# A change to a kernel

A Trainium2 kernel in raw Bass. Each change is traced through the code before it is run; then its result is given, and at the end why.

## The inputs

From the reference program:

~~~python
D_MODEL = 1024
BATCH = 1
SEQ = 512
DEPTH = 1
GRID_W = 64
CTX_LEN = 256
NA_HEADS = 8
NA_HEAD_DIM = 64
NA_WIDTH = NA_HEADS * NA_HEAD_DIM
NA_KH = 8
NA_KW = 16
NA_QB_W = 16
NA_KB_W = NA_QB_W + NA_KW
NA_NCB = GRID_W // NA_QB_W
HG_HEADS = 4
HG_DK = 128
HG_WIDTH = HG_HEADS * HG_DK
HG_CHUNK = 64
MIX_WIDTH = NA_WIDTH + HG_WIDTH
IN_COLS = 3 * NA_WIDTH + 5 * HG_WIDTH
PEER_HEADS = 8
PEER_NKEYS = 128
PEER_EXPERTS = PEER_NKEYS * PEER_NKEYS
PEER_TOPK = 16
PEER_DQ = 256
PEER_BLOCK = 128
N_MOD = 6
EPS = 1e-6
DEPTH_2 = 2
BLOCK = 128
RET_HEADS = 4
RET_DIM = 128
SB_HEADS = 8
SB_DIM = 64
DIFF_HEADS = 8
DIFF_DIM = 64
REL_BUCKETS = 32
REL_MAX_DIST = 128
D_FF = 2816
CONV_W = 3
ALPHA = (2 * DEPTH_2) ** 0.25
BETA = (8 * DEPTH_2) ** -0.25
LN_EPS = 1e-5
ROPE_BASE = 10000.0
RET_W = RET_HEADS * RET_DIM
SB_W = SB_HEADS * SB_DIM
EVEN_IN = 4 * RET_W + 3 * SB_W
EVEN_SPLITS = [RET_W, 2 * RET_W, 3 * RET_W, 4 * RET_W, 4 * RET_W + SB_W, 4 * RET_W + 2 * SB_W]
def setup_inputs(seed=0):
    out = dict(first_inputs(seed))
    for name, value in second_inputs(seed + 1).items():
        if name != "x":
            out[name + "_2"] = value
    return out
def setup_inputs(seed=0):
    import zlib
    import numpy as np
    out = dict(_drawn_inputs(seed))
    spreads = {}
    factors = {'b_mod': 4.555,
     'norm1': 4.495,
     'norm2': 13.128,
     'na_rpb': 8.0,
     'hg_lb': 4.556,
     'hg_norm': 5.717,
     'lam_q1_2': 8.0,
     'lam_k1_2': 8.0,
     'lam_q2_2': 42.44,
     'lam_k2_2': 33.528,
     'subln_g_2': 27.516,
     'conv_b_2': 6.339}
    for name, (base, spread) in spreads.items():
        noise = np.random.default_rng([zlib.crc32(name.encode()), seed]).standard_normal(out[name].shape)
        drawn = base * np.exp(spread * noise) if base else spread * noise
        out[name] = jnp.asarray(drawn.astype(out[name].dtype))
    for name, factor in factors.items():
        out[name] = (out[name] * factor).astype(out[name].dtype)
    return out
~~~

## The kernel

This version passes the check below. Parts that the changes do not touch are left out, as marked.

~~~python
from contextlib import ExitStack
import concourse.bass as bass
import numpy as np
from concourse import mybir
F32 = mybir.dt.float32
F32R = mybir.dt.float32r
U32 = mybir.dt.uint32
U8 = mybir.dt.uint8
ALU = mybir.AluOpType
ACT = mybir.ActivationFunctionType
AX = mybir.AxisListType
P = 128
# ... lines 13 to 16 left out
GRID_W, ROWS = 64, 8
NA_HEADS, NA_KH, NA_KW, QB, KB = 8, 8, 16, 16, 32
NCB = GRID_W // QB
KC0 = [min(max(QB * b - NA_KW // 2, 0), GRID_W - KB) for b in range(NCB)]
DR, DC = 2 * NA_KH - 1, 2 * NA_KW - 1
BIAS_W = KB + QB
HG_HEADS, HG_UNIT = 4, 128
PEER_HEADS, NKEYS, TOPK = 8, 128, 16
# ... lines 25 to 31 left out
LAM_INIT = 0.8 - 0.6 * float(np.exp(-0.3 * 1))
# ... lines 33 to 36 left out
BLK = 8
NSLOT = 4
NROW = 8
PARTS = [(0, 0, SLOTS // 2), (0, SLOTS // 2, SLOTS)] + [(j, 0, SLOTS) for j in range(1, TT)]
EXP_AT = [24, 88] + [SLOTS * j + 56 for j in range(1, TT - 1)]
COPY_ROWS = 256
COPIES = 2 * NKEYS * NKEYS // COPY_ROWS
SECTIONS = [("mod1", 16), ("q", 4), ("k", 4), ("v", 4), ("hq", 4), ("zf", 4), ("zb", 4), ("i", 4), ("g", 4),
            ("mod2", 24), ("mod3", 8), ("out", 8), ("wq", 16),
            ("rq", 4), ("rk", 4), ("rg", 4), ("sq", 4), ("sk", 4), ("rv", 4), ("sv", 4), ("out_e", 8),
            ("up0", 2 * FT), ("down0", FT),
            ("dq", 8), ("dk", 8), ("dv", 8), ("out_o", 8), ("up1", 2 * FT), ("down1", FT)]
FIRST, NCHUNK = {}, 0
for _name, _n in SECTIONS:
    FIRST[_name] = NCHUNK
# ... lines 52 to 61 stand in the diff
SPLIT_FROM, _n = {}, 0
for _name, _tiles in [("h1", KT), ("hc", KT), ("mix1", KT), ("h2", KT), ("x2", KT), ("mix2", KT), ("x3", KT), ("x4", KT),
                      ("mix3", KT), ("x5", KT)]:
    SPLIT_FROM[_name] = _n
    _n += _tiles
NORM_FROM = {name: KT * j for j, name in enumerate(("h1", "hc", "h2", "x2", "x3", "x4", "x5", "out"))}
PARAMS = [("norm1", KT), ("norm2", KT), ("norm_f", KT), ("b_mod", 48), ("hg_lb", 16), ("hg_norm", HG_HEADS),
          ("conv_w", 2 * 3 * 2 * FT), ("conv_b", 2 * 2 * FT), ("ln1_g", 2 * KT), ("ln1_b", 2 * KT),
          ("ln2_g", 2 * KT), ("ln2_b", 2 * KT), ("sub_g", 1), ("lam", 4), ("cc", 2 * KT),
          ("eps", 1), ("ln_eps", 1), ("one", 1), ("iota", TOPK), ("na_mask", NCB * KB)]
PCOL, NPAR = {}, 0
for _name, _n in PARAMS:
    PCOL[_name] = (NPAR, _n)
    NPAR += _n
def build(nc, t):
    ctx = ExitStack()
    place = {}
    with ctx:
# ... lines 80 to 95 left out
        PAR = sb("PAR", [P, NPAR])
        IDN, ONES = sb("IDN", [P, P]), sb("ONES", [P, P])
        IDN_R = sb("IDN_R", [P, P], F32R)
        MOD = sb("MOD", [P, 48, 2])
# ... lines 100 to 107 left out
        def bank(b, a=0, n=512):
            return PS[:, b * 512 + a:b * 512 + a + n]
# ... lines 110 to 145 left out
        QT = ar(0, 2048).rearrange("p (a b) -> p a b", a=4)
        KL = ar(2048, 2048).rearrange("p (a b) -> p a b", a=4)
        KC = ar(4096, 1024).rearrange("p (a b) -> p a b", a=4)
        V = ar(5120, 5120).rearrange("p (a b) -> p a b", a=10)
        HQ = ar(10240, 2048)
        Z = [ar(12288, 3072), ar(15360, 3072)]
# ... lines 152 to 155 left out
        MIX = ar(23552, 4096).rearrange("p (a b) -> p a b", a=8)
# ... lines 157 to 172 left out
            x1, x2 = (src.rearrange("p (n x) s -> p x n s", x=2)[:, x] for x in range(2))
            y1, y2 = (dst.rearrange("p (n x) s -> p x n s", x=2)[:, x] for x in range(2))
            cos, sin = (c.unsqueeze(1).to_broadcast([P, 2, S]) for c in (COS, SIN))
            ta, tb = (tmp[:, 1024 * j:1024 * j + 1024].rearrange("p (n s) -> p n s", n=2) for j in range(2))
            for y, c1, c2, op in ((y1, cos, sin, ALU.subtract), (y2, sin, cos, ALU.add)):
                eng.tensor_tensor(ta, x1, c1, ALU.mult)
                steps.done(eng.tensor_tensor(tb, x2, c2, ALU.mult))
                steps.wait()
                steps.done(eng.tensor_tensor(y, ta, tb, op))
                steps.wait()
        def unit(d, j, h):
            n = [4, 5, 0, 1, 2, 3][j] if d == 0 else [5, 4, 3, 2, 1, 0][j]
            return (TT * h + n if n < TT else 4 * TT + 2 * h + n - TT), n
        def slot(d, j):
            return (TT - 1 if d == 0 else 0) if j == 0 else unit(d, j + 1, 0)[1]
# ... lines 188 to 196 stand in the diff
        SS = [x.rearrange("p (h n v) -> p h n v", h=HG_HEADS, n=TT) for x in (XCF, HCF)]
        EB = [SMALL[:, 128 + 24 * d:152 + 24 * d] for d in range(2)]
        LB, OML = SMALL[:, 176:184], SMALL[:, 184:192]
        HT = ar(0, 4096).rearrange("p (a b) -> p a b", a=TT)
        KEYS = ar(4096, 2048).rearrange("p (a b) -> p a b", a=16)
        Q2 = ar(6144, 2048).rearrange("p (a b) -> p a b", a=4)
        SCALL = ar(16384, 2048 * TT).rearrange("p (t a b) -> p t a b", t=TT, a=16)
        SC = [SCALL[:, j] for j in range(TT)]
        SC2 = ar(24576, 2048).rearrange("p (a b) -> p a b", a=16)
        V16 = ar(26624, 256).rearrange("p (a b) -> p a b", a=16)
        I16 = ar(26880, 256).bitcast(U32).rearrange("p (a b) -> p a b", a=16)
        I16F = ar(27136, 256)
        TOP = ar(27392, 128).rearrange("p (a b) -> p a b", a=8)
        POS, POSH, POSL = (ar(27520 + 128 * j, 128).bitcast(U32) for j in range(3))
# ... lines 211 to 217 left out
        WEIGHT = HCF[:, 1152:1664]
        NDIAG = 8
        DIAG = HCF[:, 128:128 + NDIAG * P].rearrange("p (a b) -> p a b", a=NDIAG)
        PO = HLF.rearrange("p (a b) -> p a b", a=TT)
# ... lines 222 to 226 left out
        SDEC = NP_
        RO = EW[:, 0:2048].rearrange("p (a b) -> p a b", a=4)
        RSQ = HLF[:, 0:2048].rearrange("p (a b) -> p a b", a=4)
        RST = HLF[:, 2048:4096].rearrange("p (a b) -> p a b", a=4)
        SBL, SBP, SBA = [HLF[:, 0:SBW], EW[:, 0:SBW]], [HLF[:, SBW:2 * SBW], EW[:, SBW:2 * SBW]], HLF[:, 2 * SBW:3 * SBW]
# ... lines 232 to 242 left out
        DP = [[x[:, a + 512 * r:a + 512 * r + 512] for r in range(2)] for x, a in ((HLF, 0), (HLF, 1024), (AR, 16384))]
        DWT = [HLF[:, 2048 + 512 * j:2560 + 512 * j] for j in range(2)]
        DNM, DRS, DRI = SMALL[:, 0:64], SMALL[:, 64:128], SMALL[:, 128:192]
# ... lines 246 to 262 left out
        na = {k: sem(f"na_{k}") for k in ("bias", "s", "max", "exp", "p", "t", "pt", "av", "o", "inv")}
# ... lines 264 to 269 left out
        pk_s, pk_sc, pk_top, pk_exp, pk_idx = (sem(f"pk_{k}") for k in ("s", "sc", "top", "exp", "idx"))
        uv_copied, uv_copied_late = sem("peer_uv_copied"), sem("peer_uv_copied_late")
# ... lines 272 to 276 left out
        rt = {k: sem(f"rt_{k}") for k in ("s", "d", "av", "o", "sum", "dev", "sq", "var", "root")}
# ... lines 278 to 281 left out
        df = {k: sem(f"df_{k}") for k in ("lam", "lams", "lame", "late", "s", "max", "exp", "w", "t", "wt", "av", "o",
                                          "squares", "root", "scaled", "scaled_last", "turned")}
        dv_evac = sem("dv_evacuated")
        def copy_rows(eng, i, done):
            rows, x = slice(COPY_ROWS * (i // 2), COPY_ROWS * (i // 2 + 1)), i % 2
            eng.dma_start(PEER_UV[rows, D * x:D * x + D], t[("peer_u", "peer_v")[x]][rows]).then_inc(done, 16)
        nc_block = ctx.enter_context(nc.Block())
        @nc_block.sync
        def _(sp):
# ... lines 291 to 293 left out
            sp.dma_start(IDN[:], t["ident"]).then_inc(s_in, 16)
            sp.dma_start(ONES[:], t["ones"]).then_inc(s_in, 16)
            for c in range(FIRST["rq"]):
# ... lines 297 to 299 left out
                for i in COPIES_AFTER.get(c, ()):
                    copy_rows(sp, i, uv_copied)
            with sp.Fori(FIRST["rq"] // NSLOT, NCHUNK // NSLOT) as g:
                for j in range(NSLOT):
                    sp.wait_ge(chunk_used, g * NSLOT + (j - NSLOT + 1))
                    sp.dma_start(RING[:, j, :], t["wstream"][g * NSLOT + j]).then_inc(w_landed[j], 16)
            sp.wait_ge(phase, 4 * 17)
            sp.dma_start(t["out"], XL[:]).then_inc(s_out, 16)
            sp.wait_ge(s_out, 16)
        @nc_block.gpsimd
        def _(pool):
            steps = Steps(pool, pool_step)
            pool.dma_start(BT, t["na_bias"]).then_inc(s_bt, 16)
            barrier(pool, 1)
# ... lines 314 to 326 stand in the diff
            pool.tensor_copy(HM, XCF).then_inc(masks_ready, 1)
            barrier(pool, 3)
            for d in range(2):
                s = hg[d]
                pool.memset(AT[d], 0.0).then_inc(s["at"], 1)
                after(pool, s, "ready", 1, 1)
                for y in range(14):
                    m, half = 1 << (y // 2), y % 2
                    if y >= 2:
                        after(pool, s, "qk", y - 1, 14)
                    bv = B[:, 1024 * half:1024 * half + 1024].rearrange("p (n m) -> p n m", m=2 * m)
                    ev = EW[:, 1024 * half:1024 * half + 1024].rearrange("p (n m) -> p n m", m=2 * m)
                    lo, hi = slice(0, m), slice(m, 2 * m)
                    n = 512 // m
                    qs, ks, ref = (hi, lo, bv[:, :, m - 1:m]) if d == 0 else (lo, hi, bv[:, :, m:m + 1])
                    ref = ref.to_broadcast([P, n, m])
                    pool.tensor_tensor(ev[:, :, qs], bv[:, :, qs], ref, ALU.subtract)
                    pool.tensor_tensor(ev[:, :, ks], ref, bv[:, :, ks], ALU.subtract).then_inc(s["d"], 1)
                after(pool, s, "qk", 14, 14)
                bu, last = B.rearrange("p (u s) -> p u s", u=24), (P - 1 if d == 0 else 0)
                pool.tensor_tensor(EW.rearrange("p (u s) -> p u s", u=24),
                                   bu[:, :, last:last + 1].to_broadcast([P, 24, P]), bu,
                                   ALU.subtract).then_inc(s["d"], 1)
                barrier(pool, 4 + d)
# ... lines 351 to 358 stand in the diff
                pool.wait_ge(pk_idx, i + 1)
                for j in range(lo, hi):
                    n = SLOTS * tt + j
                    if n >= NROW:
                        pool.wait_ge(row_used, n - NROW + 1)
                    pool.indirect_dma_start(ROWS_UV[n % NROW], None, PEER_UV,
                                            bass.IndirectOffsetOnAxis(ap=IDX[:, n:n + 1], axis=0)
                                            ).then_inc(row_landed[n % NROW], 16)
            barrier(pool, 8)
            for dst, name in ((COS, "cos"), (SIN, "sin"), (ar(19456, 2048), "decay"), (ar(21504, 512), "sb_masks")):
                pool.dma_start(dst, t[name]).then_inc(s_even, 16)
            barrier(pool, 9)
            pool.wait_ge(proj[1], 8)
            pool.wait_ge(s_even, 64)
            rotary(pool, steps, RK, RKR, HCF)
# ... lines 374 to 386 left out
        def _(pe):
# ... lines 388 to 391 left out
            def tile(xs, k, cols=slice(None)):
# ... lines 393 to 427 left out
            def token_tiles(c, stationary, first, free, base):
                if free is not None:
                    pe.wait_ge(free, base)
                for j in range(4):
                    pe.wait_ge(w_split, nth_split(c + j) + 1)
                    for i, (xs, cols) in enumerate(stationary):
# ... lines 434 to 439 left out
            def token_columns(n):
                return slice(P * n, P * n + P)
# ... lines 442 to 469 left out
            def keep_clock(b, n):
                for _ in range(n):
                    pe.matmul(bank(b), IDN_R[:], eyes, start=True, stop=True)
# ... lines 473 to 481 left out
            keep_clock(6, 16)
# ... lines 483 to 488 left out
            b = tiles(FIRST["hq"], 4, H1S, "h1", main, free, b)
            pe.wait_ge(free, b - 4)
            for i in range(10):
                pe.wait_ge(free, b - 2)
                src, n = (VW, i) if i < 8 else (VC, i - 8)
                for a in range(4):
                    mm = pe.transpose(bank(b % 3, P * a, P), src[:, a, token_columns(n)], IDN[:])
                mm.then_inc(v_turned, 1)
                b += 1
            for name in ("zf", "zb"):
                b = tiles(FIRST[name], 4, H1S, "h1", main, free, b, HCS, side)
            b = token_tiles(FIRST["i"], [(H1S, token_columns(n)) for n in range(4)]
                            + [(HCS, token_columns(n)) for n in range(2)], 0, free, b)
            pe.wait_ge(free, b)
# ... lines 503 to 546 stand in the diff
                for _ in range(n):
                    i = next(made)
                    modulation(FIRST["mod2"], [i])
            for d in range(2):
                s = hg[d]
                modulate(6)
                after(pe, s, "ready", 1, 1)
                for x in range(16):
                    half = x % 2
                    if x >= 2:
                        after(pe, s, "p", x - 1, 16)
                        after(pe, s, "qk", x - 1, 14)
                    for u in range(8):
                        a = (8 * half + u) * P
                        lhs, rhs = (Z[d], HQ) if x < 2 else (QK, QK)
                        mm = pe.matmul(PS[:, a:a + P], lhs[:, a:a + P], rhs[:, a:a + P], start=True, stop=True)
# ... lines 563 to 565 left out
                keep_clock(6, 24)
                after(pe, s, "kd", 1, 1)
                after(pe, s, "p", 16, 16)
                for b in range(6):
                    for j in range(4):
                        a = 512 * b + P * j
                        mm = pe.transpose(PS[:, a:a + P], EW[:, a:a + P], IDN[:])
# ... lines 573 to 590 left out
            for h in range(HG_HEADS):
                pe.wait_ge(ho["sq"], h + 1)
                pe.matmul(bank((4, 5, 6, 0)[h]), ONES[:], HLF[:, 2048 + 512 * h:2560 + 512 * h], start=True,
# ... lines 594 to 596 left out
            keep_clock(1, 24)
            tiles(FIRST["out"], KT, MIXS, "mix1", main, n2, follow=rms(n2))
            passing(pe, 7)
            keep_clock(5, 22)
            def turn_tokens(i):
                tt, half = divmod(i, 2)
                if i >= 3:
                    pe.wait_ge(ht_evac, i - 2)
                for j in range(4):
                    mm = pe.transpose(bank(3 + i % 3, P * j, P), HL[:, 4 * half + j, P * tt:P * tt + P], IDN[:])
# ... lines 607 to 632 left out
            for k in range(KT):
                if k >= 3:
                    after(pe, nf, "res", k - 2, KT)
                for tt in range(TT):
                    mm = pe.transpose(bank(k % 3, P * tt, P), PO[:, tt, P * k:P * k + P], IDN[:])
# ... lines 638 to 641 left out
            keep_clock(5, 13)
# ... lines 643 to 648 left out
            keep_clock(7, 8)
            barrier(pe, 10)
            def rt_scores(i):
                h, j = divmod(i, TT)
                r = slice(64 * (h % 2), 64 * (h % 2) + 64)
# ... lines 654 to 660 left out
            def rt_values(i):
                h, j = divmod(i, TT)
# ... lines 663 to 665 left out
                pe.matmul(bank(3 + h % 2, P * j, S - P * j), RV[:, j, P * h:P * h + P], SDEC[i % 3][:, 0:S - P * j],
                          start=(j == 0), stop=(j == TT - 1), skip_group_check=True).then_inc(rt["av"], 1)
# ... lines 668 to 679 left out
            keep_clock(0, 12)
            barrier(pe, 11)
            def sb_scores(h):
                if h >= 2:
                    pe.wait_ge(st["a"], h - 1)
                r, a, b = slice(64 * (h % 2), 64 * (h % 2) + 64), h // 2, 3 * (h % 2)
                for j in range(4):
                    pe.matmul(bank(b, P * j, P), SBK[r, a, P * j:P * j + P], SBQ[r, a, P * j:P * j + P],
                              start=(j == 0), stop=True, skip_group_check=True)
                for j, bb, at in ((0, b + 1, 0), (1, b + 2, 0), (2, b + 2, 256)):
                    mm = pe.matmul(bank(bb, at, S - P * (j + 1)), SBK[r, a, P * j:P * j + P],
                                   SBQ[r, a, P * (j + 1):S], start=(at == 0), stop=True, skip_group_check=True)
                mm.then_inc(st["z"], 1)
            def sb_weights(h):
# ... lines 694 to 697 left out
                def add(bb, at, n, lhs, a):
                    for x in SBS[h % 2]:
                        mm = pe.matmul(bank(b + bb, at, n), lhs, x[:, a:a + n], start=False, stop=True,
                                       skip_group_check=True)
                    return mm
                pe.matmul(bank(b, 0, 512), IDN_R[:], npast.unsqueeze(1).to_broadcast([P, 4, P]), start=False, stop=True,
                          skip_group_check=True)
# ... lines 705 to 713 left out
            def sb_values(h):
# ... lines 715 to 717 left out
                r = slice(64 * (h % 2), 64 * (h % 2) + 64)
                for n, (j, at, a, w) in enumerate(((0, 0, 0, 128), (0, 128, 512, 384), (1, 128, 128, 128),
                                                   (1, 256, 896, 256), (2, 256, 256, 128), (2, 384, 1152, 128),
                                                   (3, 384, 384, 128))):
                    mm = pe.matmul(bank(6 + h % 2, at, w)[r, :], SV[:, j, 64 * h:64 * h + 64], SBA[:, a:a + w],
                                   start=(n == 0), stop=(n == 6), skip_group_check=True)
                mm.then_inc(st["o"], 1)
            sb_scores(0)
            for h in range(SB_HEADS):
                if h + 1 < SB_HEADS:
                    sb_scores(h + 1)
                if h == 0:
                    keep_clock(7, 18)
# ... lines 731 to 735 left out
            keep_clock(5, 28)
# ... lines 737 to 739 left out
            keep_clock(5, 15)
            def ffn(l):
# ... lines 742 to 754 left out
                keep_clock(5, 14)
# ... lines 756 to 783 left out
            keep_clock(5, 15)
# ... lines 785 to 791 left out
            keep_clock(4, 8)
# ... lines 793 to 797 left out
            def df_scores(i):
                h, ib = divmod(i, TT)
                n = P * (ib + 1)
                if i >= 2:
                    pe.wait_ge(df["exp"], 2 * i - 2)
                if ib == 0 and h >= DLATE:
                    pe.wait_ge(df["late"], h - DLATE + 1)
                q, k = slice(P * ib, P * ib + P), slice(0, n)
                to = [bank(2 * (i % 2) + x, 0, n) for x in range(2)]
                for x in range(2):
                    for m, y in enumerate(STRIPS):
                        pe.matmul(to[x], IDN_R[:], y[h // 4][:, h % 4, S - n:S], start=(m == 0), stop=False)
                for a, b, last in ((DQH[:, h], DKH[h], False), (DQH[:, h], DKL[:, h], False), (DQL[:, h], DKH[h], True)):
                    for x in range(2):
                        r = slice(64 * x, 64 * x + 64)
                        mm = pe.matmul(to[x], a[r, q], b[r, k], start=False, stop=last)
                mm.then_inc(df["s"], 1)
            def df_turn(i):
# ... lines 816 to 818 left out
                for j in range(i % TT + 1):
                    mm = pe.transpose(bank(4 + i % 2, P * j, P), DP[i % 3][0][:, P * j:P * j + P], IDN[:])
                mm.then_inc(df["t"], 1)
            def df_values(i):
                h, ib = divmod(i, TT)
# ... lines 824 to 831 left out
                mm.then_inc(df["av"], 1)
            for i in range(n_df + 3):
                if i < n_df:
                    df_scores(i)
                if i < 3:
                    keep_clock(6, 6)
# ... lines 838 to 841 left out
            def turn_head(h):
# ... lines 843 to 850 left out
                for ib in range(TT):
                    mm = pe.transpose(bank(3 + h % 3, P * ib, P), DO[:, h, P * ib:P * ib + P], IDN[:])
                mm.then_inc(df["turned"], 1)
            keep_clock(0, 6)
            for h in range(2):
                turn_head(h)
            keep_clock(0, 8)
# ... lines 858 to 860 left out
            keep_clock(5, 15)
# ... lines 862 to 864 left out
        def _(act):
# ... lines 866 to 868 left out
            def root(out, src, scale, eps):
                steps.done(act.activation(out, src, ACT.Ln, scale=scale, bias=par(eps)))
                steps.wait()
                return act.activation(out, out, ACT.Exp, scale=-0.5)
# ... lines 873 to 880 left out
            def scale(s, gain, shift, to):
                for k in range(KT):
                    after(act, s, "scaled", k + 1, KT)
                    act.activation(to[:, k, :], HL[:, k, :], ACT.Identity, scale=gain(k), bias=shift(k)).then_inc(norm_out, 1)
# ... lines 885 to 903 left out
            for k in range(KT):
                act.wait_ge(ctx_scaled, k + 1)
                act.activation(HC[:, k, :], HC[:, k, :], ACT.Identity, scale=A1[:, k, 1:2],
                               bias=MOD[:, k, 1:2]).then_inc(norm_out, 1)
# ... lines 908 to 912 left out
            for i in range(4):
                chunk(FIRST["q"] + i)
                done(act.activation(QT[:, i, :].rearrange("p (b r c) -> p r b c", b=NCB, r=ROWS),
                                    bank(b % 3).rearrange("p (r b c) -> p r b c", r=ROWS, b=NCB), ACT.Copy,
                                    scale=0.125))
                b += 1
            for i in range(4):
                chunk(FIRST["k"] + i)
                act.activation(KL[:, i, :], bank(b % 3), ACT.Copy)
                done(act.activation(KC[:, i, :], bank(3 + b % 3, 0, C), ACT.Copy))
                b += 1
            for i in range(4):
                chunk(FIRST["v"] + i)
                for w in range(NCB):
                    act.activation(VW[:, i, 2 * P * w:2 * P * w + 2 * P].rearrange("p (r j) -> p r j", r=ROWS),
                                   bank(b % 3).rearrange("p (r w) -> p r w", r=ROWS)[:, :, KC0[w]:KC0[w] + KB], ACT.Copy)
                done(act.activation(VC[:, i, :], bank(3 + b % 3, 0, C), ACT.Copy))
# ... lines 930 to 934 left out
            for i in range(10):
                act.wait_ge(v_turned, i + 1)
                done(act.activation(V[:, i, :], bank(b % 3), ACT.Copy))
                b += 1
            for d, name in enumerate(("zf", "zb")):
                for i in range(4):
                    chunk(FIRST[name] + i)
                    act.activation(Z[d][:, 512 * i:512 * i + 512], bank(b % 3), ACT.Sigmoid)
                    done(act.activation(Z[d][:, 2048 + C * i:2048 + C * i + C], bank(3 + b % 3, 0, C), ACT.Sigmoid))
                    b += 1
            chunk(FIRST["i"] + 3)
            for i in range(6):
                done(act.activation(IV[:, i, :], bank(i), ACT.Copy))
                b += 1
            for i in range(4):
                chunk(FIRST["g"] + i)
# ... lines 951 to 969 stand in the diff
                if d == 0:
                    act.wait_ge(lb_ready, 1)
                    act.activation(LB, LB, ACT.Sigmoid).then_inc(lb_ready, 1)
                after(act, s, "f", 1, 1)
                act.activation(EW, EW, ACT.Ln).then_inc(s["lf"], 1)
                after(act, s, "ready", 1, 1)
                act.activation(QE[d], B[:, 0:2048], ACT.Exp).then_inc(s["qe"], 1)
                last = P - 1 if d == 0 else 0
                act.activation(EB[d].unsqueeze(2), B.rearrange("p (u s) -> p u s", u=24)[:, :, last:last + 1],
                               ACT.Exp).then_inc(s["qe"], 1)
                for y in range(14):
                    after(act, s, "d", y + 1, 15)
                    e = EW[:, 1024 * (y % 2):1024 * (y % 2) + 1024]
                    act.activation(e, e, ACT.Exp).then_inc(s["e"], 1)
                after(act, s, "d", 15, 15)
                act.activation(EW, EW, ACT.Exp).then_inc(s["e"], 1)
                for b in range(6):
                    after(act, s, "kt", b + 1, 6)
                    act.activation(Z[d][:, 512 * b:512 * b + 512], bank(b), ACT.Copy).then_inc(s["kz"], 1)
                barrier(act, 4 + d)
            act.preload_act_table_set(LN_EXP)
            for h in range(HG_HEADS):
                act.wait_ge(ho["o"], h + 1)
                act.activation(HLF[:, 512 * h:512 * h + 512], bank(h), ACT.Copy)
                act.activation(HLF[:, 2048 + 512 * h:2560 + 512 * h], bank(h), ACT.Square).then_inc(ho["sq"], 1)
# ... lines 995 to 1000 left out
            for i in range(16 + 2):
                if i < 16:
# ... lines 1003 to 1005 left out
                    act.activation(Q2[:, i % 4, :], bank(i % 3), ACT.Copy).then_inc(wq_evac, 1)
                if i >= 2:
                    q = i - 2
                    if q < 2 * TT:
                        tt, half = divmod(q, 2)
                        act.wait_ge(ht_full, q + 1)
                        act.activation(HT[:, tt, 512 * half:512 * half + 512], bank(3 + q % 3), ACT.Copy).then_inc(ht_evac, 1)
                    act.wait_ge(pk_s, q + 1)
                    act.activation(SCALL[:, :, q, :], bank(6 + q % 2).rearrange("p (t b) -> p t b", t=TT),
                                   ACT.Copy).then_inc(pk_sc, 1)
            def top_exp(i):
                lo, hi = PARTS[i][1:]
                act.wait_ge(pk_top, i + 1)
                act.activation(EXPV[:, lo:hi], EXPV[:, lo:hi], ACT.Exp).then_inc(pk_exp, 1)
            top_exp(0)
            for tt in range(TT):
                for j in range(0, SLOTS, 2):
# ... lines 1023 to 1025 left out
                    for i, (tile_of, lo, hi) in enumerate(PARTS):
# ... lines 1027 to 1031 left out
                    for x in range(2):
                        act.activation(WEIGHT[:, n + x:n + x + 1], GA[:, n + x:n + x + 1], ACT.Copy,
                                       scale=GATE[:, n + x:n + x + 1]).then_inc(weight_ready, 1)
                    for x in range(2):
# ... lines 1036 to 1038 left out
                        act.activation(DIAG[:, (n + x) % NDIAG, :], IDN[:], ACT.Copy,
                                       scale=WEIGHT[:, n + x:n + x + 1]).then_inc(diag_ready, 1)
                act.wait_ge(row_used, SLOTS * (tt + 1))
                for x in range(2):
                    act.activation(PO[:, tt, 512 * x:512 * x + 512], bank(2 * (tt % 2) + x), ACT.Copy).then_inc(po_evac, 1)
# ... lines 1044 to 1048 left out
            for name, dst, func, by in (("rq", RQ, ACT.Copy, 1.0), ("rk", RK, ACT.Copy, 1.0), ("rg", RG, ACT.Silu, 1.0),
                                        ("sq", SBQ, ACT.Copy, 0.125), ("sk", SBK, ACT.Copy, 1.0)):
# ... lines 1051 to 1054 left out
            for name, dst, first in (("rv", RV, 4), ("sv", SV, 0)):
                chunk(FIRST[name] + 3)
                for i in range(TT):
                    act.activation(dst[:, i, :], bank(first + i), ACT.Copy).then_inc(free, 1)
            barrier(act, 10)
            act.preload_act_table_set(LN_EXP)
            for h in range(RET_HEADS):
                act.wait_ge(rt["av"], TT * (h + 1))
                act.activation(RO[:, h, :], bank(3 + h % 2), ACT.Copy).then_inc(rt["o"], 1)
# ... lines 1064 to 1072 left out
            def sb_exp(h):
# ... lines 1074 to 1076 left out
                act.activation(SBA[:, 0:512], bank(3 * (h % 2)), ACT.Exp)
                act.activation(tail(SBA), wide(3 * (h % 2) + 1), ACT.Exp).then_inc(st["a"], 1)
            for h in range(SB_HEADS):
# ... lines 1080 to 1086 left out
                steps.done(act.activation(x, x, ACT.Exp, scale=-1.0))
                steps.wait()
                act.activation(x, x, ACT.Ln, bias=par("one")).then_inc(st["l"], 1)
# ... lines 1090 to 1096 left out
            def ffn(l):
                u, cw, cb = up[l], PCOL["conv_w"][0] + 3 * 2 * FT * l, PCOL["conv_b"][0] + 2 * FT * l
                c0 = FIRST[f"up{l}"]
                def pair(g, j):
                    for x in (2 * j, 2 * j + 1):
# ... lines 1102 to 1104 left out
                        act.activation(HL[:, x, :], bank(x % 4), ACT.Identity,
                                       scale=PAR[:, bass.ds(g * BLK + (cw + 2 * 2 * FT + x), 1)],
                                       bias=PAR[:, bass.ds(g * BLK + (cb + x), 1)]).then_inc(u["c"], 1)
# ... lines 1108 to 1110 left out
                with act.Fori(0, 2 * FT // BLK) as g:
                    for j in range(4):
                        pair(g, j)
                for j in range(2 * FT % BLK // 2):
                    pair(2 * FT // BLK, j)
# ... lines 1116 to 1122 left out
            for x in range(2):
                chunk(FIRST["dv"] + 4 * x + 3)
                for i in range(TT):
                    act.activation(DV[:, i, 512 * x:512 * x + 512], bank(4 - 4 * x + i), ACT.Copy).then_inc(dv_evac, 1)
            barrier(act, 15)
            act.wait_ge(df["lams"], 1)
            act.activation(LAMS[:, 2:4], bank(7, 0, 2), ACT.Exp).then_inc(df["lame"], 1)
# ... lines 1130 to 1133 left out
            for i in range(n_df + 4):
                if i < n_df:
# ... lines 1136 to 1139 left out
                    for x in range(2):
                        act.activation(DP[i % 3][x][:, 0:n], bank(2 * (i % 2) + x, 0, n), ACT.Exp,
                                       bias=DNM[:, 2 * i + x:2 * i + x + 1],
                                       accum_out=DRS[:, 2 * i + x:2 * i + x + 1]).then_inc(df["exp"], 1)
                if 2 <= i < n_df + 2:
# ... lines 1145 to 1147 left out
                    if k >= 2:
                        act.wait_ge(df["av"], k - 1)
                    act.activation(DWT[k % 2][:, 0:n], bank(4 + k % 2, 0, n), ACT.Copy).then_inc(df["wt"], 1)
                if i >= 4:
                    k = i - 4
                    act.wait_ge(df["av"], k + 1)
                    act.activation(DO[:, k // TT, P * (k % TT):P * (k % TT) + P], bank(6 + k % 2, 0, P), ACT.Copy,
# ... lines 1155 to 1164 left out
        def _(dve):
# ... lines 1166 to 1187 left out
            def split_mix(*which):
                for k in which or range(KT):
                    split_tile(MIX[:, k, :], MIXS[0][:, k, :], MIXS[1][:, k, :], x_split)
# ... lines 1191 to 1207 left out
            dve.tensor_copy(IDN_R[:], IDN[:]).then_inc(eye_ready, 1)
# ... lines 1209 to 1215 left out
            dve.tensor_tensor(MOD[:, 0:16, :], bank(7, 0, 32).rearrange("p (t x) -> p t x", x=2),
                              par("b_mod")[:, 0:16].unsqueeze(2).to_broadcast([P, 16, 2]), ALU.add
                              ).then_inc(mod_ready, 1)
            dve.wait_ge(mod_ready, 1)
            dve.scalar_tensor_tensor(A1[:], MOD[:, 8:16, :], 1.0,
                                     par("norm1").unsqueeze(2).to_broadcast([P, KT, 2]), ALU.add, ALU.mult
                                     ).then_inc(mod_ready, 1)
            first_chunks("q")
            for k in range(KT):
                split_norm("h1", k, HL, H1S)
            for k in range(KT):
                split_norm("hc", k, HC, HCS)
            barrier(dve, 1)
            chunks("q", ahead)
# ... lines 1230 to 1253 stand in the diff
            dve.tensor_tensor(LB, lb0[:, 0:8], lb0[:, 8:16], ALU.subtract).then_inc(lb_ready, 1)
            dve.wait_ge(lb_ready, 2)
            steps.done(dve.tensor_scalar(OML, LB, -1.0, 1.0, ALU.mult, ALU.add))
            dve.wait_ge(masks_ready, 1)
            for d in range(2):
                s = hg[d]
                steps.wait()
                for h in range(HG_HEADS):
                    c = HG_HEADS * d + h
                    for a, n in ((512 * h, 512), (2048 + C * h, C)):
                        steps.done(dve.tensor_scalar(Z[d][:, a:a + n], Z[d][:, a:a + n], OML[:, c:c + 1],
                                                     LB[:, c:c + 1], ALU.mult, ALU.add))
                steps.wait()
                dve.tensor_scalar(EW, Z[d], LN_MIN, None, ALU.max).then_inc(s["f"], 1)
# ... lines 1268 to 1283 left out
                for y in range(14):
                    m, a = 1 << (y // 2), 1024 * (y % 2)
                    view = lambda x: x[:, a:a + 1024].rearrange("p (n m) -> p n m", m=2 * m)
                    lo, hi = slice(0, m), slice(m, 2 * m)
# ... lines 1288 to 1310 left out
            for h in range(HG_HEADS):
                o, r = HLF[:, 512 * h:512 * h + 512], EW[:, 512 * h:512 * h + 512]
# ... lines 1313 to 1315 left out
                dve.scalar_tensor_tensor(MIX[:, 4 + h, :], o, par("hg_norm")[:, h:h + 1], G[:, h, :], ALU.mult, ALU.mult)
            barrier(dve, 6)
            dve.wait_ge(chunk_used, FIRST["mod2"] + 32)
# ... lines 1319 to 1335 left out
            def dots(k):
                for n in range(dots_made[0], dots_made[0] + k):
# ... lines 1338 to 1340 left out
                    dve.scalar_tensor_tensor(JUNK[n % 2], ROWS_UV[n % NROW][:, 0:D], 1.0, HT[:, n // SLOTS, :], ALU.mult,
                                             ALU.mult, accum_out=RAW[:, n:n + 1]).then_inc(dotted, 1)
# ... lines 1343 to 1364 left out
            def best_pairs(i, between):
# ... lines 1366 to 1369 left out
                heads, cols = range(h0, h1), slice(lo, hi)
                both = slice(2 * lo, 2 * hi)
# ... lines 1372 to 1412 left out
                for x, e in enumerate((eq, eq2)):
# ... lines 1414 to 1417 left out
                for e, sel in ((eq, SEL1), (eq2, SEL2)):
                    steps.done(dve.tensor_reduce(sel[:, cols], e.rearrange("p (n a) -> p n a", a=TOPK), AX.X, ALU.add))
                    between(2)
                steps.wait()
                one = slice(SLOTS * tt + lo, SLOTS * tt + hi)
# ... lines 1423 to 1427 left out
                steps.done(dve.tensor_reduce(total, by_head(EXPV), AX.X, ALU.add))
                steps.wait()
                steps.done(dve.reciprocal(total, total))
# ... lines 1431 to 1465 left out
            for i in range(RET_HEADS * TT):
                h, j = divmod(i, TT)
                n = S - P * j
                dve.wait_ge(rt["s"], i + 1)
                if i >= 3:
                    dve.wait_ge(rt["av"], i - 2)
# ... lines 1472 to 1476 left out
            for h in range(RET_HEADS):
# ... lines 1478 to 1480 left out
                dve.tensor_tensor(MIX[:, h, :], RO[:, h, :], RG[:, h, :], ALU.mult)
# ... lines 1482 to 1485 left out
            def sb_out(h):
                r = slice(64 * (h % 2), 64 * (h % 2) + 64)
                dve.wait_ge(st["o"], h + 1)
                dve.tensor_copy(MIX[r, 4 + h // 2, :], bank(6 + h % 2)[r, :]).then_inc(st["ev"], 1)
# ... lines 1490 to 1517 left out
            def ffn(l, *norm):
                u, cw, c0 = up[l], PCOL["conv_w"][0] + 3 * 2 * FT * l, FIRST[f"up{l}"]
                def pair(g, j):
# ... lines 1521 to 1537 left out
                with dve.Fori(0, 2 * FT // BLK) as g:
                    for j in range(4):
                        pair(g, j)
                for j in range(2 * FT % BLK // 2):
                    pair(2 * FT // BLK, j)
# ... lines 1543 to 1581 left out
            for i in range(n_df + 5):
                if i < n_df:
# ... lines 1584 to 1586 left out
                    dve.tensor_reduce(DNM[:, 2 * i:2 * i + 2], both[:, :, 0:n], AX.X, ALU.max, negate=True
                                      ).then_inc(df["max"], 1)
                if 1 <= i <= n_df:
                    k = i - 1
                    dve.wait_ge(df["exp"], 2 * k + 2)
                    steps.done(dve.reciprocal(DRI[:, 2 * k:2 * k + 2], DRS[:, 2 * k:2 * k + 2]))
# ... lines 1593 to 1598 left out
                if i >= 5:
# ... lines 1600 to 1604 left out
                    dve.scalar_tensor_tensor(DJUNK[k % TT], o, 1.0, o, ALU.mult, ALU.mult, accum_out=DSS[:, k:k + 1]
# ... lines 1606 to 1637 left out
def constants():
# ... lines 1639 to 1650 left out
    na = np.zeros((ROWS, QB, NCB, KB), f)
    for b in range(NCB):
        q, k = QB * b + np.arange(QB), KC0[b] + np.arange(KB)
        start = np.clip(q - NA_KW // 2, 0, GRID_W - NA_KW)
        ok = (k[None, :] >= start[:, None]) & (k[None, :] < start[:, None] + NA_KW)
        na[:, :, b] = np.where(ok, 0.0, MASKED)
    t["na_mask"] = na.reshape(P, -1)
    dh = 128
    inv = (10000.0 ** (-np.arange(0, dh, 2, dtype=f) / f(dh))).astype(f)
    ang = (np.arange(S, dtype=f)[None, :] * inv[:, None]).astype(f)
# ... lines 1661 to 1663 left out
    dec = np.where(rel[:, None] >= 0, np.exp(log_g[None, :, None] * np.maximum(rel, 0)[:, None]) * dh ** -0.5, 0.0)
# ... lines 1665 to 1674 left out
def layout(a):
# ... lines 1676 to 1681 left out
    stream = {"mod1": feature_chunks(w_mod[:, :2 * D]), "mod2": feature_chunks(w_mod[:, 2 * D:5 * D]),
# ... lines 1683 to 1699 left out
    for j, name in enumerate(("lam_q1_2", "lam_k1_2", "lam_q2_2", "lam_k2_2")):
# ... lines 1701 to 1710 left out
    rpb = np.pad(a["na_rpb"][0], ((0, 0), (0, 0), (QB, KB)))
    bias = np.stack([rpb[:, NA_KH - 1 - r:2 * NA_KH - 1 - r, NA_KW - 1 - q:NA_KW - 1 - q + BIAS_W]
                     for r in range(ROWS) for q in range(QB)])
    rel = np.concatenate([a["rel_bias_2"], np.full((1, DIFF_HEADS), MASKED, np.float32)])
    return {"wstream": np.concatenate([stream[n] for n, _ in SECTIONS]),
            "par": np.concatenate([params[n] for n, _ in PARAMS], 1),
            "xl": tokens(a["x"][0]), "xc": tokens(a["ctx"][0]),
            "na_bias": bias, "keys": a["peer_keys"][0].reshape(16, NKEYS, P).transpose(2, 0, 1),
# ... lines 1719 to 1734 left out
~~~

## The check

Each version is built for the chip and then run in the instruction-level simulator with its race detector on. The run must end, and the outputs must be finite and agree with the reference within bounds. A version can fail by a data race, a semaphore race, a deadlock, NaN or inf, wrong values, a read of memory that it has not written, or a refusal by the build. The simulator fills memory that was never written with NaN and refuses most reads of bytes that still belong to an earlier tile.

## Change 1, to the kernel above

~~~diff
--- before.py
+++ after.py
@@ -52,10 +52,10 @@
     NCHUNK += _n
 COPIES_AFTER, _n = {}, 0
 for _c in range(FIRST["q"], FIRST["rq"]):
-    _more = 2 if FIRST["mod2"] <= _c < FIRST["out"] and _c % 4 == 0 else 1
+    _more = 2 if _c % (2 if _c < FIRST["mod2"] else 4) == 0 and _c < FIRST["out"] else 1
     COPIES_AFTER[_c] = range(_n, _n + _more)
     _n += _more
-assert _n + NA_HEADS * NCB == COPIES
+assert _n + NA_HEADS // 2 * NCB == COPIES
 WHOLE = [(FIRST[_name], dict(SECTIONS)[_name]) for _name in ("mod1", "mod2", "mod3")]
 def nth_split(c):
     return c - sum(n for first, n in WHOLE if first < c)
@@ -188,9 +188,11 @@
         HLF, HCF, XCF = (x[:].rearrange("p k s -> p (k s)") for x in (HL, HC, XC))
         BT = EW.rearrange("p (h k m) -> p h k m", h=NA_HEADS, k=NA_KH)
         HM = HLF[:, 3072:3584].bitcast(U8)
-        NP_ = [HLF[:, 512 * j:512 * j + 512] for j in range(3)]
-        NPT = [HLF[:, 1536 + 512 * j:2048 + 512 * j] for j in range(2)]
-        NBM = [HCF[:, 256 * j:256 * j + 256] for j in range(3)]
+        NP_ = [HLF[:, 512 * j:512 * j + 512] for j in range(4)]
+        NPT = [HLF[:, 2048 + 512 * j:2560 + 512 * j] for j in range(2)]
+        NBM = [HCF[:, 256 * j:256 * j + 256] for j in range(4)]
+        NA_STEPS = NA_HEADS // 2 * NCB
+        HALVES = [slice(0, 64), slice(64, P)]
         NEGMAX, ROWSUM, ROWINV = (SMALL[:, 32 * j:32 * j + 32] for j in range(3))
         B = HLF[:, 0:3072]
         QE, AT, QK = [ar(0, 2048), ar(2048, 2048)], [ar(4096, 2048), ar(6144, 2048)], ar(8192, 2048)
@@ -314,13 +316,15 @@
             barrier(pool, 2)
             pool.dma_start(XCF, t["level_masks"]).then_inc(s_hm, 16)
             pool.wait_ge(s_bt, 16)
-            for i in range(NA_HEADS * NCB):
-                h, b = divmod(i, NCB)
+            for i in range(2 * NA_STEPS):
+                pair, b = divmod(i // 2, NCB)
+                h = 2 * pair + i % 2
                 off = QB * b - KC0[b]
-                if i >= 3:
-                    pool.wait_ge(na["s"], i - 2)
-                copy_rows(pool, COPIES - 1 - i, uv_copied_late)
-                pool.tensor_tensor(NBM[i % 3].rearrange("p (k j) -> p k j", k=NA_KH), BT[:, h, :, QB - off:QB - off + KB],
+                if i >= 4:
+                    pool.wait_ge(na["s"], i - 3)
+                if i % 2 == 0:
+                    copy_rows(pool, COPIES - 1 - i // 2, uv_copied_late)
+                pool.tensor_tensor(NBM[i % 4].rearrange("p (k j) -> p k j", k=NA_KH), BT[:, h, :, QB - off:QB - off + KB],
                                    par("na_mask")[:, KB * b:KB * b + KB].unsqueeze(1).to_broadcast([P, NA_KH, KB]),
                                    ALU.add).then_inc(na["bias"], 1)
             pool.wait_ge(s_hm, 16)
@@ -351,8 +355,8 @@
             barrier(pool, 6)
             pool.dma_start(KEYS, t["keys"]).then_inc(s_keys, 16)
             barrier(pool, 7)
-            pool.wait_ge(uv_copied, 16 * (COPIES - NA_HEADS * NCB))
-            pool.wait_ge(uv_copied_late, 16 * NA_HEADS * NCB)
+            pool.wait_ge(uv_copied, 16 * (COPIES - NA_STEPS))
+            pool.wait_ge(uv_copied_late, 16 * NA_STEPS)
             pool.wait_ge(chunk_used, FIRST["wq"] + 16)
             pool.wait_ge(pk_s, 16)
             for i, (tt, lo, hi) in enumerate(PARTS):
@@ -503,44 +507,47 @@
             tiles(FIRST["g"], 4, H1S, "h1", main, free, b)
             keep_clock(7, 8)
             barrier(pe, 2)
-            n_na = NA_HEADS * NCB
-            def na_scores(i):
-                h, b = divmod(i, NCB)
-                r = slice(64 * (h % 2), 64 * (h % 2) + 64)
-                pe.wait_ge(na["bias"], i + 1)
-                if i >= 3:
-                    pe.wait_ge(na["exp"], i - 2)
-                lhs = QT[r, h // 2, P * b:P * b + P]
-                win = KL[r, h // 2, :].rearrange("p (r w) -> p r w", r=ROWS)[:, :, KC0[b]:KC0[b] + KB]
-                pe.matmul(bank(i % 3, 256, 256), lhs, KC[r, h // 2, :], start=True, stop=True)
-                pe.matmul(bank(i % 3, 0, 256), lhs, win, start=True, stop=False)
-                pe.matmul(bank(i % 3, 0, 256), IDN[:], NBM[i % 3], start=False, stop=True).then_inc(na["s"], 1)
-            def na_turn(i):
-                pe.wait_ge(na["p"], i + 1)
-                if i >= 2:
-                    pe.wait_ge(na["pt"], i - 1)
-                for j in range(4):
-                    mm = pe.transpose(bank(3 + i % 2, P * j, P), NP_[i % 3][:, P * j:P * j + P], IDN[:])
-                mm.then_inc(na["t"], 1)
-            def na_values(i):
-                h, b = divmod(i, NCB)
-                r = slice(64 * (h % 2), 64 * (h % 2) + 64)
-                pe.wait_ge(na["pt"], i + 1)
-                if i >= 2:
-                    pe.wait_ge(na["o"], i - 1)
+            def na_scores(t):
+                pair, b = divmod(t, NCB)
+                pe.wait_ge(na["bias"], 2 * t + 2)
+                if t >= 2:
+                    pe.wait_ge(na["exp"], 2 * t - 2)
+                for x, r in enumerate(HALVES):
+                    pe.matmul(bank(2 * (t % 2) + x, 256, 256), QT[r, pair, P * b:P * b + P], KC[r, pair, :],
+                              start=True, stop=True)
+                for x, r in enumerate(HALVES):
+                    win = KL[r, pair, :].rearrange("p (r w) -> p r w", r=ROWS)[:, :, KC0[b]:KC0[b] + KB]
+                    pe.matmul(bank(2 * (t % 2) + x, 0, 256), QT[r, pair, P * b:P * b + P], win, start=True, stop=False)
+                for x in range(2):
+                    pe.matmul(bank(2 * (t % 2) + x, 0, 256), IDN[:], NBM[(2 * t + x) % 4], start=False,
+                              stop=True).then_inc(na["s"], 1)
+            def na_turn(t):
+                for x in range(2):
+                    pe.wait_ge(na["p"], 2 * t + x + 1)
+                    if t >= 1:
+                        pe.wait_ge(na["pt"], 2 * t + x - 1)
+                    for j in range(4):
+                        mm = pe.transpose(bank(4 + x, P * j, P), NP_[(2 * t + x) % 4][:, P * j:P * j + P], IDN[:])
+                    mm.then_inc(na["t"], 1)
+            def na_values(t):
+                pair, b = divmod(t, NCB)
+                pe.wait_ge(na["pt"], 2 * t + 2)
+                if t >= 2:
+                    pe.wait_ge(na["o"], t - 1)
                 for j, w in enumerate((2 * b, 2 * b + 1, 8, 9)):
-                    mm = pe.matmul(bank(5 + i % 2, 0, P)[r, :], V[:, w, 64 * h:64 * h + 64],
-                                   NPT[i % 2][:, P * j:P * j + P], start=(j == 0), stop=(j == 3))
+                    for x, r in enumerate(HALVES):
+                        mm = pe.matmul(bank(6 + t % 2, 0, P)[r, :], V[:, w, 64 * (2 * pair + x):64 * (2 * pair + x) + 64],
+                                       NPT[x][:, P * j:P * j + P], start=(j == 0), stop=(j == 3), skip_group_check=True)
                 mm.then_inc(na["av"], 1)
-            for i in range(n_na + 3):
-                if i < n_na:
-                    na_scores(i)
-                if i < 2:
-                    keep_clock(7, 4)
-                if 2 <= i < n_na + 2:
-                    na_turn(i - 2)
-                if i >= 3:
-                    na_values(i - 3)
+            na_scores(0)
+            keep_clock(7, 6)
+            for t in range(NA_STEPS + 2):
+                if t + 1 < NA_STEPS:
+                    na_scores(t + 1)
+                if t >= 2:
+                    na_values(t - 2)
+                if 1 <= t <= NA_STEPS:
+                    na_turn(t - 1)
             barrier(pe, 3)
             made = iter(range(32))
             def modulate(n):
@@ -951,19 +958,21 @@
                 done(act.activation(G[:, i, :], bank(b % 3), ACT.Silu))
                 b += 1
             barrier(act, 2)
-            n_na = NA_HEADS * NCB
-            for i in range(n_na + 2):
-                if i < n_na:
-                    act.wait_ge(na["max"], i + 1)
-                    if i >= 3:
-                        act.wait_ge(na["t"], i - 2)
-                    act.activation(NP_[i % 3], bank(i % 3), ACT.Exp, bias=NEGMAX[:, i:i + 1],
-                                   accum_out=ROWSUM[:, i:i + 1]).then_inc(na["exp"], 1)
-                if i >= 2:
-                    act.wait_ge(na["t"], i - 1)
-                    if i >= 4:
-                        act.wait_ge(na["av"], i - 3)
-                    act.activation(NPT[(i - 2) % 2], bank(3 + (i - 2) % 2), ACT.Copy).then_inc(na["pt"], 1)
+            for t in range(NA_STEPS + 2):
+                if t >= 2:
+                    for x in range(2):
+                        act.wait_ge(na["t"], 2 * t + x - 3)
+                        if t >= 3:
+                            act.wait_ge(na["av"], t - 2)
+                        act.activation(NPT[x], bank(4 + x), ACT.Copy).then_inc(na["pt"], 1)
+                if t < NA_STEPS:
+                    for x in range(2):
+                        i = 2 * t + x
+                        act.wait_ge(na["max"], i + 1)
+                        if t >= 2:
+                            act.wait_ge(na["t"], i - 3)
+                        act.activation(NP_[i % 4], bank(2 * (t % 2) + x), ACT.Exp, bias=NEGMAX[:, i:i + 1],
+                                       accum_out=ROWSUM[:, i:i + 1]).then_inc(na["exp"], 1)
             barrier(act, 3)
             for d in range(2):
                 s = hg[d]
@@ -1230,24 +1239,25 @@
             for name in ("k", "v", "hq", "zf", "zb", "i", "g"):
                 chunks(name)
             barrier(dve, 2)
-            n_na = NA_HEADS * NCB
-            for i in range(n_na + 3):
-                if i < n_na:
-                    dve.wait_ge(na["s"], i + 1)
-                    dve.tensor_reduce(NEGMAX[:, i:i + 1], bank(i % 3), AX.X, ALU.max, negate=True).then_inc(na["max"], 1)
-                if 1 <= i <= n_na:
-                    k = i - 1
-                    dve.wait_ge(na["exp"], k + 1)
-                    dve.reciprocal(ROWINV[:, k:k + 1], ROWSUM[:, k:k + 1]).then_inc(na["inv"], 1)
-                    dve.wait_ge(na["inv"], k + 1)
-                    dve.tensor_scalar(NP_[k % 3], NP_[k % 3], ROWINV[:, k:k + 1], None, ALU.mult).then_inc(na["p"], 1)
-                if i >= 3:
-                    k = i - 3
-                    h, b = divmod(k, NCB)
-                    r = slice(64 * (h % 2), 64 * (h % 2) + 64)
-                    dve.wait_ge(na["av"], k + 1)
-                    dve.tensor_copy(MIX[r, h // 2, :].rearrange("p (r w) -> p r w", r=ROWS)[:, :, QB * b:QB * b + QB],
-                                    bank(5 + k % 2, 0, P)[r, :].rearrange("p (r w) -> p r w", r=ROWS)
+            for t in range(NA_STEPS + 3):
+                if t < NA_STEPS:
+                    for x in range(2):
+                        i = 2 * t + x
+                        dve.wait_ge(na["s"], i + 1)
+                        dve.tensor_reduce(NEGMAX[:, i:i + 1], bank(2 * (t % 2) + x), AX.X, ALU.max,
+                                          negate=True).then_inc(na["max"], 1)
+                if 1 <= t <= NA_STEPS:
+                    i = 2 * t - 2
+                    dve.wait_ge(na["exp"], 2 * t)
+                    dve.reciprocal(ROWINV[:, i:i + 2], ROWSUM[:, i:i + 2]).then_inc(na["inv"], 1)
+                    dve.wait_ge(na["inv"], t)
+                    for k in (i, i + 1):
+                        dve.tensor_scalar(NP_[k % 4], NP_[k % 4], ROWINV[:, k:k + 1], None, ALU.mult).then_inc(na["p"], 1)
+                if t >= 3:
+                    pair, b = divmod(t - 3, NCB)
+                    dve.wait_ge(na["av"], t - 2)
+                    dve.tensor_copy(MIX[:, pair, :].rearrange("p (r w) -> p r w", r=ROWS)[:, :, QB * b:QB * b + QB],
+                                    bank(6 + (t - 3) % 2, 0, P).rearrange("p (r w) -> p r w", r=ROWS)
                                     ).then_inc(na["o"], 1)
             barrier(dve, 3)
             lb0 = par("hg_lb")
~~~

### Trace

1. The hunks in order.
 - `COPIES_AFTER`: new spacing, and the assert now uses `NA_HEADS // 2 * NCB`.
 - Buffers: `NP_` 4 slots and `NPT` 2 slots in HLF, `NBM` 4 slots in HCF, new `NA_STEPS` and `HALVES`.
 - Pool: 32 bias tiles, a late copy on even trips only, and new final wait values.
 - PE: score banks 0..3, transposes in 4 and 5, values in 6 and 7; semaphores bias, s, exp, p, pt, t, o, av.
 - ACT: `NPT` copies come first in a trip, then two exps.
 - DVE: two maxima, one paired reciprocal, two scalings, one 128-partition copy to MIX.

2. Do the copies add up? COPIES = 2*16384/256 = 128. `mod1` has 16 chunks and the eight 4-chunk sections end at 48 = FIRST["mod2"]; `out` starts at 80, `wq` at 88, `rq` at 104. The range 16..103 gives 88 copies. Even chunks in 16..47 add 16, and multiples of 4 in 48..79 add 8, so _n = 112. `_n + NA_HEADS // 2 * NCB` = 112 + 16 = 128, so the assert holds. Pool's late copies are `COPIES - 1 - i // 2` on even i, which is 127 down to 112. All indices are disjoint and complete. The final waits are 16*112 and 16*16, the exact totals. The DMA warning about several DMAs sharing one semaphore concerns intermediate values; each wait here asks for the full total.

3. Do the buffers overlap? `NP_` covers HLF 0..2047, `NPT` covers 2048..3071, and `HM` is 3072..3583, which pool writes near the end of this phase. They touch but do not overlap. HLF has 8*512 = 4096 columns. `NBM` covers HCF 0..1023 of 2048. Other views of HLF and HCF printed here (B, SS, WEIGHT, DIAG among them) belong to phases after barrier 3. HL and HC feed `split_norm` before `barrier(dve, 1)`. Lines 152 to 155 are left out and may define further views, but the NA views are written only after barrier 2.

4. Bias slots. Pool trip i uses `NBM[i % 4]` and, for i >= 4, waits s >= i-3. The matmul of tile i-4 gives increment number i-3. At i = 4 this is s >= 1; at i = 31 it is s >= 28. PE step t waits bias >= 2t+2, covering tiles 2t and 2t+1. Head and column block: i = 13 gives divmod(6, 4) = (1, 2), h = 3, b = 2; PE at t = 6, x = 1 has pair 1, b = 2, rows 64..127, slot 13 % 4 = 1. They agree.

5. Score banks. Step t uses banks 2(t%2) and 2(t%2)+1. For t >= 2 the wait is exp >= 2t-2: at t = 2 it is 2, the exps of tiles 0 and 1; at t = 15 it is 28, tiles 26 and 27. DVE's max read of the same bank precedes exp through `act.wait_ge(na["max"], i + 1)`. In one bank the order is KC (start, columns 256..511), win (start, columns 0..255), then bias (start False). The second start clears bits but no data and KC is never accumulated onto, so the bias adds onto columns whose bits win has just set. That closes it.

6. Row tiles. Could two K=64 matmuls from different row tiles meet in one bank, which the Trainium skill's PSUM page says collides? x = 0 uses rows 0..63 and only even banks (0, 2); x = 1 uses rows 64..127 and only odd banks (1, 3). The separate banks close this. The K=128 bias matmul follows in its own bank, covers both row groups, and cannot run beside either as an independent row tile.

7. Maximum and exp. DVE reads bank 2(t%2)+x after s >= 2t+x+1. While it reads bank 0, PE may write bank 1, another bank. ACT's exp of tile i waits max >= i+1. For t >= 2 it also waits t >= i-3, the transposes of tile i-4, the last reader of `NP_[i % 4]`. Tile 4 waits 1; tile 31 waits 28. DVE's in-place scaling of tile i-4 comes before that transpose through p.

8. Paired reciprocal. At trip t, i = 2t-2, exp >= 2t covers both `ROWSUM` columns. One increment of inv per pair makes `dve.wait_ge(na["inv"], t)` exact: 1 at t = 1, 16 at t = 16. The scalings read `ROWINV` after that wait, so the same-engine hazard is covered. The last columns are 30 and 31 of 32.

9. Turn. `na_turn(t)` waits p >= 2t+x+1. Bank 4+x was last read for pair t-1 at pt number 2(t-1)+x+1 = 2t+x-1, the value waited. For t = 1, x = 0 it is 1. ACT trip t copies pair t-2, waiting t >= 2t+x-3: trip 2 gives 1 and 2, trip 17 gives 31 and 32. Overwriting `NPT[x]` needs pair t-3's values; av >= t-2 is that pair's count.

10. Values. `na_values(t)` waits pt >= 2t+2 and, for t >= 2, o >= t-1, the evacuation of pair t-2 from the same bank. The two heads' groups interleave in one bank: j=0 starts x=0, then x=1, then both accumulate. Does x=1's start wipe x=0's bits? x=0 writes partitions 0..63 (quadrants 0 and 1), x=1 writes 64..127 (quadrants 2 and 3). The PSUM page gives the zero region as bank times written quadrants, and calls groups in different quadrants of one bank independent. It also allows different column tiles in one bank at once. Both operands span K=128, so no row tiles are involved. `skip_group_check=True` covers the group check. The increment sits on the last matmul, and matmuls complete in program order, so x=0's result is covered too.

11. DVE evacuation. Trip t takes pair t-3 after av >= t-2. Bank 6+(t-3)%2 matches PE's 6+t%2. The copy takes all 128 partitions into `MIX[:, pair, :]`, equal to the two half copies formerly made for heads 2*pair and 2*pair+1. It is fp32 from PSUM to SBUF, a legal read.

12. Deadlock, first trips. PE: scores(0), keep_clock, scores(1) (no exp wait), then t=1: scores(2) waits exp >= 2. DVE trip 0 supplies max 1 and 2, ACT trip 0 supplies exps. turn(0) needs p 2: DVE trip 1 needs s >= 4 and exp >= 2, both available. ACT trip 1 gives exp 4. PE t=2: scores(3) passes; values(0) needs pt 2, from the start of ACT trip 2, which needs t 2 from turn(0). turn(1) needs p 4 from DVE trip 2, which needs s >= 6 from scores(2).

13. Middle trip t=8. PE scores(9) needs exp 16 (ACT trip 7). values(6) needs pt 14 (ACT trip 8, needing turn(6) and av 6, both from PE trip 7) and o 5 (DVE trip 7, needing av 5). turn(7) needs p 16 (DVE trip 8, needing scores(8) from PE trip 7) and pt 14. ACT's exps of pair 8 need max 18 from DVE trip 8. Every edge points to an earlier action. At the end PE t=17 runs values(15), and DVE trip 18 waits av >= 16. No cycle, no missing increment.

14. Clock matmuls. `keep_clock(7, 6)` writes bank 7 after scores(0). The first values in bank 7 are values(1), a later PE instruction with start. No other engine reads bank 7 before that in this phase.

15. Names. `for t in range(...)` makes `t` local in the PE, ACT and DVE bodies, hiding the tensor dictionary. A `t["..."]` in one of those bodies would fail; pool keeps `i` and still uses `t[...]`. The printed PE, ACT and DVE lines contain no such use; part of them is left out. `pair` as an integer in PE and DVE does not disturb the `pair` defined inside `ffn`. ACT's counter `b` is not rebound.

16. Weighing. No counted wait is off, no buffers meet, and the loops drain. The riskiest access is the interleaved pair of accumulation groups in bank 6+t%2. It closes through `[r, :]` with `HALVES`, which gives each head its own quadrants. A small remainder is the hidden lines' use of `t` or of HLF 2560..3071. The forecast is that the version passes.

Verdict before the run: it passes the check (chance of passing: 87 in 100).

### Result

The version passed the check. It also gave the right result on a Trainium2 chip.

## Why change 1 passed

A near version deadlocked:

~~~text
DeadlockException: Deadlock detected!
simulate(): machine quiescent with 58 timeline(s) still parked — deadlock:
  core 0 I-13627: parked on SemWait { wait: SyncWait { sync_type: semaphore, id: 196, ant_name: Some("rows_dotted"), wait_mode: sem_ge_imm, wait_value: Some(2), wait_reg: None }, receive_overhead_ns: 8 }
  core 0 I-18611: parked on SemWait { wait: SyncWait { sync_type: semaphore, id: 187, ant_name: Some("row_landed0"), wait_mode: sem_ge_imm, wait_value: Some(16), wait_reg: None }, receive_overhead_ns: 7 }
[cut]
~~~

From that version to this one:

~~~diff
--- before.py
+++ after.py
@@ -317,6 +317,7 @@
             pool.dma_start(XCF, t["level_masks"]).then_inc(s_hm, 16)
             pool.wait_ge(s_bt, 16)
-            for i in range(NA_HEADS * NCB):
-                h, b = divmod(i, NCB)
+            for i in range(2 * NA_STEPS):
+                pair, b = divmod(i // 2, NCB)
+                h = 2 * pair + i % 2
                 off = QB * b - KC0[b]
                 if i >= 4:
@@ -355,6 +356,6 @@
             pool.dma_start(KEYS, t["keys"]).then_inc(s_keys, 16)
             barrier(pool, 7)
-            pool.wait_ge(uv_copied, 16 * (COPIES - NA_HEADS * NCB))
-            pool.wait_ge(uv_copied_late, 16 * NA_HEADS * NCB)
+            pool.wait_ge(uv_copied, 16 * (COPIES - NA_STEPS))
+            pool.wait_ge(uv_copied_late, 16 * NA_STEPS)
             pool.wait_ge(chunk_used, FIRST["wq"] + 16)
             pool.wait_ge(pk_s, 16)
~~~

The easiest break is the count of row copies. Pool now issues a late copy only `if i % 2 == 0`, so 32 trips make 16 copies and `uv_copied_late` ends at 16 * 16 = 256. The sync queue issues the other 112, so `uv_copied` ends at 16 * 112 = 1792. The line `pool.wait_ge(uv_copied_late, 16 * NA_STEPS)` asks for exactly 256, and its neighbour for 1792. The assert 112 + 16 = 128 ties both to `COPIES`.

The near version kept `16 * NA_HEADS * NCB` = 512. With halved late copies, which the shown difference leaves alone, 512 is never reached. Its other wait, 1536, could be met. Pool then never issues `indirect_dma_start`, so `row_landed0` never reaches 16. The message shows one instruction parked on exactly that, and one on `rows_dotted` >= 2, likely the weights behind the dot products. The printed part of the message, which is cut, does not name Pool's own wait; the code gives it.

The rule comes from the code: a wait must not exceed the increments ever issued. The near version also paired bias tiles wrongly (`divmod(i, NCB)` gives h = 0, b = 1 at i = 1, where PE needs h = 1, b = 0). That would not deadlock; its values were not run to an output.

The interleaved accumulation groups hold because `HALVES` puts them in different quadrants, which the PSUM page calls independent.

The trace in hindsight. The forecast was right. Step 2 covers the near version's fault: it counted 16 late copies and found both final waits equal to the totals, 1792 and 256. Step 4 matched the pool's head and column block with PE's, closing the bias pairing. Step 10 closed the shared value bank. Recounted: 88 + 24 = 112 copies from the sync queue, and the waits at trips 8 and 17. Step 15 rested partly on left-out lines about the local name `t`; the passing build and run settle that doubt, along with the hidden views of step 3 as far as the check and the one chip run reach.

To carry over. When a change halves how often a loop issues a DMA, recount every later wait on that DMA's semaphore as 16 times the number still issued, and check that any index shared with the consumer follows the new order.
